# A change to a kernel

A Trainium2 kernel in raw Bass. Each change is traced through the code before it is run; then its result is given, and at the end why.

## The inputs

From the reference program:

~~~python
D_MODEL = 2048
BATCH = 1
SEQ = 512
DEPTH = 1
DEC_BATCH = 8
DEC_SEQ = 8
PAST_LEN = 2048
PAGE_SIZE = 128
HEAD_DIM_A = 64
N_HEADS_A = D_MODEL // 128
N_KV_A = N_HEADS_A // 4
GROUP_A = N_HEADS_A // N_KV_A
WINDOW = 128
ATTN_BLOCK = 128
N_HEADS_R = 8
DK_R = D_MODEL // (4 * N_HEADS_R)
DV_R = 2 * DK_R
RET_CHUNK = 128
PEER_HEADS = 8
N_KEYS = 128
N_EXPERTS = N_KEYS * N_KEYS
PEER_TOPK = 16
D_KEY = 256
D_KEY_HALF = D_KEY // 2
PEER_BLOCK = 128
PLE_DIM = 256
ROPE_THETA = 10000.0
EPS = 1e-6
NEG_INF = -1e30
IN_SIZES = (N_HEADS_A * HEAD_DIM_A, N_KV_A * HEAD_DIM_A, N_KV_A * HEAD_DIM_A,
            N_HEADS_R * DK_R, N_HEADS_R * DK_R, N_HEADS_R * DV_R, N_HEADS_R * DV_R,
            D_MODEL, D_MODEL)
IN_COLS = sum(IN_SIZES)
kernel_name = "hybrid_swa_retention_peer_step"
_drawn_inputs = setup_inputs
def setup_inputs(seed: int = 0) -> dict:
    key = jax.random.key(seed)
    ks = jax.random.split(key, 24)
    f = jnp.float32
    nrm = lambda k, shape, s=1.0: jax.random.normal(k, shape, f) * s
    gain = lambda k, shape: 1.0 + 0.02 * jax.random.normal(k, shape, f)
    return {
        "x_prompt": nrm(ks[0], (BATCH, SEQ, D_MODEL)),
        "x_sample": nrm(ks[1], (DEC_BATCH, DEC_SEQ, D_MODEL)),
        "cache_k_win": nrm(ks[2], (DEPTH, DEC_BATCH, WINDOW, N_KV_A, HEAD_DIM_A)),
        "cache_v_win": nrm(ks[3], (DEPTH, DEC_BATCH, WINDOW, N_KV_A, HEAD_DIM_A)),
        "state_ret": nrm(ks[4], (DEPTH, DEC_BATCH, N_HEADS_R, DK_R, DV_R)),
        "p_prompt": nrm(ks[5], (DEPTH, BATCH, SEQ, PLE_DIM)),
        "p_sample": nrm(ks[6], (DEPTH, DEC_BATCH, DEC_SEQ, PLE_DIM)),
        "ln1": gain(ks[7], (DEPTH, D_MODEL)),
        "w_in": nrm(ks[8], (DEPTH, D_MODEL, IN_COLS), D_MODEL ** -0.5),
        "attn_sinks": nrm(ks[9], (DEPTH, N_HEADS_A), 0.5),
        "ln_ret": gain(ks[10], (DEPTH, N_HEADS_R * DV_R)),
        "w_branch_attn": nrm(ks[11], (DEPTH, N_HEADS_A * HEAD_DIM_A, D_MODEL), (N_HEADS_A * HEAD_DIM_A) ** -0.5),
        "w_branch_ret": nrm(ks[12], (DEPTH, N_HEADS_R * DV_R, D_MODEL), (N_HEADS_R * DV_R) ** -0.5),
        "w_out": nrm(ks[13], (DEPTH, D_MODEL, D_MODEL), D_MODEL ** -0.5),
        "ln2": gain(ks[14], (DEPTH, D_MODEL)),
        "w_peer_query": nrm(ks[15], (DEPTH, D_MODEL, PEER_HEADS * D_KEY), D_MODEL ** -0.5),
        "peer_sub_keys": nrm(ks[16], (DEPTH, 2, N_KEYS, D_KEY_HALF), D_KEY_HALF ** -0.5),
        "peer_u": nrm(ks[17], (DEPTH, N_EXPERTS, D_MODEL), D_MODEL ** -0.5),
        "peer_v": nrm(ks[18], (DEPTH, N_EXPERTS, D_MODEL), PEER_HEADS ** -0.5),
        "ln_ple": gain(ks[19], (DEPTH, D_MODEL)),
        "w_ple_gate": nrm(ks[20], (DEPTH, D_MODEL, D_MODEL), D_MODEL ** -0.5),
        "w_ple_proj": nrm(ks[21], (DEPTH, PLE_DIM, D_MODEL), PLE_DIM ** -0.5),
        "ln_final": gain(ks[22], (D_MODEL,)),
    }
def setup_inputs(seed=0):
    import zlib
    import numpy as np
    out = dict(_drawn_inputs(seed))
    spreads = {}
    factors = {'attn_sinks': 31.979, 'ln_ret': 11.412, 'ln_ple': 200.0, 'ln_final': 22.543, 'ln2': 9.599}
    for name, (base, spread) in spreads.items():
        noise = np.random.default_rng([zlib.crc32(name.encode()), seed]).standard_normal(out[name].shape)
        drawn = base * np.exp(spread * noise) if base else spread * noise
        out[name] = __import__('jax').numpy.asarray(drawn.astype(out[name].dtype))
    for name, factor in factors.items():
        out[name] = (out[name] * factor).astype(out[name].dtype)
    return out
~~~

## The kernel

This version passes the check below. Parts that the changes do not touch are left out, as marked.

~~~python
from contextlib import ExitStack, contextmanager
import numpy as np
import concourse.bass as bass
from concourse import mybir
F32 = mybir.dt.float32
F32R = mybir.dt.float32r
U32 = mybir.dt.uint32
ALU = mybir.AluOpType
ACT = mybir.ActivationFunctionType
AX = mybir.AxisListType
P = 128
D = 2048
KD = D // P
NP_TOK, NB_S, NS_S = 512, 8, 8
T = NP_TOK + NB_S * NS_S
# ... lines 16 to 20 left out
PH, NK, TOPK = 8, 128, 16
# ... lines 22 to 29 left out
N_SPILL = 40
# ... lines 31 to 33 left out
B_Q = B_O + KD * 2
B_U = B_Q + KD * 2
NCHUNK = NK
GRP = 4
NG = NCHUNK // GRP
GT = 32
NGT = T // GT
NPRE = NG
PRE = NPRE * GRP
TX = 64
TG = P + TX
XS = TX // NG
GR_X = 4 + XS
NK_G = GR_X * NG
TD = T - TG
ND = TD // GT
UA = 24
UG = 4 * ND
# ... lines 52 to 54 left out
NV = 8 * NG
SKIP = NV
SGRP = 2 * GRP
NS = NG // 2
# ... lines 59 to 64 stand in the diff
A_O = A_BR + 2 * KD
A_Q = A_O + KD
A_PG = A_Q + KD
# ... lines 68 to 80 left out
        self.eng, self.sem, self.n, self.loops = eng, sem, 0, []
    def did(self, ins):
        ins.then_inc(self.sem, 1)
        self.n += 1
    def wait(self, back=0):
        v = self.n - back
        for reg, per in self.loops:
            v = reg * per + v
        self.eng.wait_ge(self.sem, v)
# ... lines 90 to 98 left out
def at_step(base, loops, scale=1):
    v = base
    for reg, per in loops:
        v = reg * (per * scale) + v
    return v
def halves(ap):
    return ap.rearrange("p (a b) -> p a b", a=2)
def build(nc, d, o):
    ctx = ExitStack()
    with ctx:
        base = (nc.sbuf_base + 63) // 64 * 64
        limit = base + nc.sbuf_bytes_remaining - 64
        def at(name, shape, dt, offset):
            size = 4
            for s in shape[1:]:
                size *= s
            assert offset % 4 == 0 and base + offset + size <= limit, (name, offset, size, limit - base)
            return nc.alloc_sbuf_tensor_at(name, shape, dt, offset=base + offset)
        def run(start, *items):
            out = []
            for name, shape, dt in items:
                out.append(at(name, shape, dt, start))
                size = 4
                for s in shape[1:]:
                    size *= s
                start += (size + 31) // 32 * 32
            return out, start
        TB = T * 4
        (raw, whi, wlo), e = run(0, ("w_raw", [P, 2, 8, P], F32), ("w_hi", [P, 2, 8, P], F32R),
                                 ("w_lo", [P, 2, 8, P], F32R))
        (ones, ident, iota, lns, ln_ret, sink_q, nsink_q, sink_r, nsink_r, sub_k, cdec, rms_m, rstd), e = run(
            e, ("ones", [P, P], F32), ("ident", [P, P], F32), ("iota", [P, P], F32),
            ("lns", [P, 4, KD], F32), ("ln_ret_c", [P, HR], F32), ("sink_q", [P, 8, 2], F32),
            ("nsink_q", [P, 8, 2], F32), ("sink_r", [P, 1], F32), ("nsink_r", [P, 1], F32),
            ("sub_k", [P, 2, NK], F32), ("cdec", [P, 2, 4], F32), ("rms_m", [P, T], F32), ("rstd", [P, T], F32))
        gsp = at("gsp", [P, 2, T], F32, e - 2 * TB)
        rA = e
        rX = rA
        rM = rA + KD * TB
# ... lines 138 to 153 left out
        (kb, vr_s), _ = run(rT, ("kb", [P, NB_S, P], F32), ("vr_s", [P, DVR], F32))
        (spill, stg), _ = run(rA + 34 * TB, ("spill", [P, 2, T], F32), ("stg", [P, 2, T], F32))
        (att, s_prompt, mkd), _ = run(
            rA + 36 * TB, ("att", [P, 2, 2, P], F32), ("s_prompt", [P, 4, P], F32), ("mkd", [P, HR, NB_S], F32))
# ... lines 158 to 161 left out
        (cross, intra, qs), _ = run(rZ, ("cross", [P, 4, 192], F32), ("intra", [P, HR, P], F32),
                                    ("qs", [P, NB_S, 2, 4 * NS_S], F32))
# ... lines 164 to 170 left out
        (ck, cv, mask_c), _ = run(rR, ("ck", [P, 2, 2, P], F32), ("cv", [P, 2, 256], F32), ("mask_c", [P, P], F32))
        s0 = [at(f"s0_{t}", [P, NB_S, P], F32, offset) for t, offset in enumerate((rK, rS, rS + 4096, rR))]
        (gn_sq, head_h), _ = run(rZ, ("gn_sq", [P, 2, T], F32), ("head_h", [P, HR, HR], F32))
# ... lines 174 to 180 left out
        (br_t,), _ = run(rZ, ("br_t", [P, 3, T], F32))
        (qf, work, tv, ti, wv, wi, comb, hot, bv, bi, bab, bf, gij, gmx), e = run(
            rM, ("qf", [P, 2, T], F32), ("work", [P, TT, NK], F32), ("tv", [P, TT, 16, TOPK], F32),
            ("ti", [P, TT, 16, TOPK], F32), ("wv", [P, TT, TOPK], F32), ("wi", [P, TT, TOPK], U32),
            ("comb", [P, PH, 256], F32), ("hot", [P, P, TOPK], F32), ("bv", [P, TT, PH, TOPK], F32), ("bi", [P, P], U32),
            ("bab", [P, 2, P], U32), ("bf", [P, 2, P], F32), ("gij", [P, TT, 3, P], F32),
            ("gmx", [P, TT, PH], F32))
        rT_I = rH - 2656
        assert e <= rT_I
        (row_i, act_i, g_sel, sel_x, tok, tok_x, part), e = run(
            rT_I, ("row_i", [P, NG, GR_X], U32), ("act_i", [P, NG, GR_X], U32), ("g_sel", [P, NG, GR_X], F32), ("sel_x", [P, TX], F32),
            ("tok", [P, 1], F32), ("tok_x", [P, 1], F32), ("part", [P, 1], F32))
        assert e <= rH
        (gij_t, oh_cur, oh_j), _ = run(
            rZ, ("gij_t", [P, T, 3], F32), ("oh_cur", [P, 2, GT, 3], F32), ("oh_j", [P, 2, 4, P], F32R))
        (g_st, oh_i, oh_hi), e = run(rM, ("g_st", [P, 2, NK, GT], F32), ("oh_i", [P, 2, 4, 2, P], F32R),
                                     ("oh_hi", [P, 2, GT], F32R))
        assert e <= rT_I
# ... lines 199 to 207 stand in the diff
            ("rows", [P, GR_X - 1, D], F32), ("acc", [P, D], F32))
        assert e <= rZ
# ... lines 210 to 216 stand in the diff
        v_block = v_rows.rearrange("(n k p) (j m c) -> n j m p k c", k=GRP, p=P, j=8, m=2)
        w_value = d["w"][W_V:W_V + NV].rearrange("(n j) p (m k c) -> n j m p k c", j=8, m=2, k=GRP)
        def v_place(b):
            return W_V + 16 * (b // 16) + 8 * (b % 2) + b % 16 // 2
        act_flat = d["asp"].rearrange("c p (t o) -> (c p t) o", o=1)
# ... lines 222 to 224 left out
        (proj, sg, rms2, rstd2), _ = run(rM, ("proj", [P, KD, T], F32), ("sg", [P, 2, T], F32),
                                         ("rms2", [P, T], F32), ("rstd2", [P, T], F32))
        p_hi = at("p_hi", [P, 2, T], F32R, rZ + 4 * TB)
        p_raw, p_lo = at("p_raw", [P, 2, T], F32, rR), at("p_lo", [P, 2, T], F32R, rR)
        PS = ctx.enter_context(nc.psum_tensor("PS", [P, 8, 512], F32))
# ... lines 230 to 245 left out
        S = {n: ctx.enter_context(nc.semaphore("s_" + n)) for n in names}
        s_raw = [S["raw0"], S["raw1"]]
        s_hi, s_lo, s_used, s_free_a, s_free_b = S["hi"], S["lo"], S["used"], S["free_a"], S["free_b"]
        block = ctx.enter_context(nc.Block())
        @block.sync
        def _(sp):
            def loads(b0, b1, skip=0):
                with sp.Fori(0, (b1 - b0) // 2) as i:
                    for u in range(2):
                        sp.wait_ge(s_lo, i * 2 + (b0 + u - 1))
# ... lines 256 to 261 left out
            def gates_in(g):
                u = g % 2
                if g == G_PUT:
                    sp.wait_ge(S["g_ev"], 8 * ND + 2)
                    for q in range(2):
                        sp.wait_ge(S[f"gput{q}"], 16 * (ND // 2))
                if g >= G_PUT + 2:
                    sp.wait_ge(S["fuc"], GRP * (g - 1 - G_PUT))
                sp.dma_start(gates[:, u].rearrange("p b i t -> p b (i t)"),
                              d["g_scr"][0:ND, :, GRP * g:GRP * (g + 1)].rearrange("b j i t -> j b (i t)")
                              ).then_inc(S[f"fgc{u}"], 16)
            def fused_in(g):
                if g:
# ... lines 275 to 290 stand in the diff
            loads(2, B_U + 2 * GATES_AT[0] + 2)
            for t in range(GATES_AT[0], NCHUNK - 1):
                for q in range(2):
                    load(B_U + 2 * t + 2 + q)
                if t in GATES_AT:
                    gates_in(G_PUT + GATES_AT.index(t))
                if t in FUSE_AT:
                    fused_in(FUSE_AT.index(t))
# ... lines 299 to 305 stand in the diff
            sp.wait_ge(s_used, B_PG)
            for b in range(2, 4):
                value_load(b)
# ... lines 309 to 327 stand in the diff
                sp.dma_start(raw[:, u].rearrange("p m c -> p (m c)"), d["w"][B_PG + SKIP + u]).then_inc(s_raw[u], 16)
            loads(B_PG + 2, N_BLOCKS, SKIP)
            for n in range(KD // 2):
                sp.wait_ge(S["yd"], 2 * n + 2)
                sp.dma_start(o["y"][:, 2 * n:2 * n + 2], x[:, 2 * n:2 * n + 2]).then_inc(S["out"], 16)
            sp.wait_ge(S["out"], 16 * (KD // 2))
            sp.wait_ge(S["win_out"], 32)
            sp.wait_ge(S["kv_out"], 32)
            sp.wait_ge(S["sp_out"], 16)
            for u in range(2):
                sp.wait_ge(S[f"spill{u}"], 16 * (N_SPILL // 2))
                sp.wait_ge(S["s0_out"], 64)
        @block.gpsimd
        def _(pool):
# ... lines 342 to 383 left out
            def gates(p):
# ... lines 385 to 432 left out
            for u in range(2):
                pool.wait_ge(S[f"spill{u}"], 16 * (N_SPILL // 2))
# ... lines 435 to 446 left out
            pool.dma_start(x[:], d["xT"]).then_inc(S["x_again"], 16)
            def split(b, loops=()):
# ... lines 449 to 463 stand in the diff
                with pool.Fori(0, n // 2) as i:
                    for u in range(2):
                        put(t0 + u, [i])
            puts(0, UA)
            with pool.Fori(0, ND // 2) as i:
                for u in range(2):
                    for c in range(4):
                        put(UA + 4 * u + c, [i], 4)
# ... lines 472 to 506 stand in the diff
            for g in range(NG):
                for i in range(GR_X):
# ... lines 509 to 512 left out
            def add_square(r, k):
# ... lines 514 to 516 left out
                nc.gpsimd.tensor_tensor(ss[:], ss[:], sq4[:, k % 4], ALU.add).then_inc(S["ssq"], 1)
# ... lines 518 to 522 left out
        def _(act):
            def split(b, loops=()):
                act.wait_ge(s_raw[b % 2], at_step(16 * (b // 2 + 1), loops, 8))
                if b >= 2:
                    act.wait_ge(s_used, at_step(b - 1, loops))
                nc.scalar.activation(whi[:, b % 2], raw[:, b % 2], ACT.Copy).then_inc(s_hi, 1)
# ... lines 529 to 743 left out
            def plain(t, loops=(), per=2):
                bl = [(r, 2 * per) for r in loops]
                split(B_U + 2 * t + 2, bl)
                split(B_U + 2 * t + 3, bl)
                gelu_out(t, [(r, per // 2) for r in loops])
# ... lines 749 to 764 left out
            with act.Fori(0, ND // 2 - 1) as i:
                for c in range(8):
                    plain(UA + 8 + c, [i], 8)
                    relay(i * 4 + c // 2, 6 + c % 2)
# ... lines 769 to 783 stand in the diff
                if b >= 4:
                    act.wait_ge(S["v_used"], at_step(b - 3, bl))
                elif b < 2:
                    act.wait_ge(s_used, B_PG - 1 + b)
                nc.scalar.activation(v_slot(b)[1], v_slot(b)[0], ACT.Copy).then_inc(S["v_hi"], 1)
            for t in range(UA + UG, NCHUNK - 1):
                plain(t)
                if t - UA - UG < len(late):
# ... lines 792 to 815 stand in the diff
                act.wait_ge(S["v_used"], NV - 3 + u)
                nc.scalar.activation(whi[:, u], raw[:, u], ACT.Copy).then_inc(s_hi, 1)
            def square(r, k):
# ... lines 819 to 823 left out
                    act.wait_ge(S["ssq"], (KD - 1) * r + max(k - 4, 0))
                    dst = sq4[:, k % 4]
# ... lines 826 to 832 stand in the diff
                    split(B_PG + 1 + (k + 1) // 4)
            split(B_PG + 6)
# ... lines 835 to 837 left out
            def sigmoid(t):
                act.wait_ge(s_free_b, N_SPILL + NCHUNK + t + 1)
                nc.scalar.activation(sg[:, t % 2], sg[:, t % 2], ACT.Sigmoid).then_inc(S["sgm"], 1)
            def squared_and_weighed(t):
# ... lines 842 to 844 left out
                nc.scalar.activation(x[:, t], x[:, t], ACT.Copy, scale=lns[:, 3, t:t + 1]).then_inc(S["xl"], 1)
# ... lines 846 to 858 left out
        def _(dve):
            ch = Chain(dve, S["chain"])
            v = nc.vector
            def split(b, loops=()):
                dve.wait_ge(s_hi, at_step(b + 1, loops))
                v.tensor_tensor(wlo[:, b % 2], raw[:, b % 2], whi[:, b % 2].bitcast(F32), ALU.subtract
                                ).then_inc(s_lo, 1)
# ... lines 866 to 1208 left out
            def add_output(j):
# ... lines 1210 to 1212 left out
                xt = halves(x[:, j])
# ... lines 1214 to 1235 left out
            def query(t, loops=()):
                bl, tl = [(r, 4) for r in loops], [(r, 2) for r in loops]
# ... lines 1238 to 1344 left out
                              ).then_inc(S["trf_g"], 1)
            dve.wait_ge(S["trf_g"], TT)
# ... lines 1347 to 1360 stand in the diff
            for r, tt, first in fix:
                ch.did(v.tensor_scalar(tok[r], part[r], float(first), None, ALU.add))
                ch.did(v.scalar_tensor_tensor(f_sel[r, :, 0:4], four(gij[r, tt, 1]), float(NK), four(gij[r, tt, 2]),
                                              ALU.mult, ALU.add))
            for r in parts:
# ... lines 1366 to 1376 stand in the diff
                u = b % 2
                if n == 0 and b >= 2:
                    dve.wait_ge(S[f"gput{u}"], at_step(16 * (b // 2), [(r, 16) for r in loops]))
                both = PS[:, 2 * (n % 2):2 * (n % 2) + 2].rearrange("p b (q r i) -> p (b q) i r", q=2, r=2)
                v.tensor_reduce(g_st[:, u, :, 4 * n:4 * n + 4].rearrange("p i q -> p q i"), both, axis=AX.X,
                                op=ALU.add).then_inc(S["g_ev"], 1)
            def one_hots(b, loops=()):
# ... lines 1384 to 1391 left out
                for n in range(8):
                    dve.wait_ge(S["g_mm"], at_step(8 * b + n + 1, l8))
# ... lines 1394 to 1409 left out
            dve.sem_inc(S["g_ev"], 2)
# ... lines 1411 to 1415 left out
            for n in (6, 7):
                dve.wait_ge(S["g_mm"], 8 * ND + n - 5)
                gate_out(ND - 1, n)
            dve.wait_ge(S["oh"], TD // 4)
# ... lines 1420 to 1452 stand in the diff
            turns = [(s, i) for s in range(NS)
                     for i in ((7, 8, 9, 10, 11, 12, 13) if s == 0 else
                               (1, 2, 3, 4, 5, 6, 7, 8, 9, 10, 11, 12, 13) if s < 6 else
                               (1, 2, 3, 4, 5, 6, 8, 9, 10, 11, 12, 13))]
# ... lines 1457 to 1462 stand in the diff
                        for m in range(2):
                            if m == 0:
# ... lines 1465 to 1472 stand in the diff
                    if not last or i < 13:
                        value_low(16 * s + i + 3)
                    if (s, i) in turns:
                        n = turns.index((s, i))
                        if n % GR_X == 0:
                            picked(n // GR_X)
                        axpy(n)
                    if last and i == 13:
                        dve.wait_ge(S["p"], 16)
                        for q in range(2):
# ... lines 1483 to 1505 stand in the diff
                    v.tensor_tensor(xt, xt, src[:, :, c], ALU.add).then_inc(S["gx"], 1)
            def projected(n):
                q, m = n // 4, n % 4
                if m < 3:
                    dve.wait_ge(S["vt"], 8 * NS + 3 * q + m + 1)
# ... lines 1511 to 1513 left out
            def low_part(k):
                dve.wait_ge(S["hhi"], 4 * KD + k + 1)
                v.scalar_tensor_tensor(h_lo[:, k], x[:, k], lns[:, 2, k:k + 1], h_hi[:, k].bitcast(F32), ALU.mult,
                                       ALU.subtract).then_inc(S["h_done"], 1)
            def root(r):
# ... lines 1519 to 1521 left out
                if r == 2:
                    split(B_PG + 7)
                dve.wait_ge(S["rt"], 3 if r == 2 else 5)
# ... lines 1525 to 1534 stand in the diff
                    low_part((n - 3) // 2)
                if n in (5, 9, 13):
# ... lines 1537 to 1543 left out
            def ple(t, loops=(), more=True):
                bl, tl = [(r, 4) for r in loops], [(r, 2) for r in loops]
                more = more and (t > 0 or loops)
                if more:
                    split(B_PG + 6 + 2 * t, bl)
                dve.wait_ge(s_used, at_step(B_PG + 6 + 2 * t, bl))
                v.tensor_tensor(halves(sg[:, t % 2]), ring_b(t), halves(rstd2[:]), ALU.mult).then_inc(s_free_b, 1)
                if more:
                    split(B_PG + 7 + 2 * t, bl)
                dve.wait_ge(S["sgm"], at_step(t + 1, tl))
# ... lines 1554 to 1567 left out
        def _(pe):
            mm = nc.tensor.matmul
            def tile(dst, w, slot_k, xh, xl, ks, first, last, at=0):
                slot, m, kt = slot_k
                wh = whi[:, slot].rearrange("p (m k) c -> p m k c", k=kt)
                wl = wlo[:, slot].rearrange("p (m k) c -> p m k c", k=kt)
# ... lines 1574 to 1908 left out
            def query(t, loops=()):
                pe.wait_ge(s_free_a, at_step(A_Q + t - 1, [(r, 2) for r in loops]))
                if t == 0:
                    for s in range(2):
                        pe.wait_ge(s_lo, B_Q + s + 1)
                        for k in range(8):
                            pe.wait_ge(S["h_done"], 2 * KD + 8 * s + k + 1)
                            ins = tile(ring_a(0), None, (s, 0, 8), h_hi, h_lo, [8 * s + k], s + k == 0, s * k == 7,
                                       at=k)
# ... lines 1918 to 1941 left out
            def plain(t, loops=()):
                pe.wait_ge(s_free_b, at_step(N_SPILL + t - 1, [(r, 2) for r in loops]))
                full_tile(ring_b(t), B_U + 2 * t, h_hi, h_lo, [(r, 4) for r in loops], None if t or loops else 3 * KD)
# ... lines 1945 to 1962 left out
            with pe.Fori(0, UG // 2) as i:
                for c in range(2):
                    t = UA + c
                    pe.wait_ge(s_free_b, i * 2 + (N_SPILL + t - 1))
                    for s in range(2):
                        pe.wait_ge(s_lo, i * 4 + (B_U + 2 * t + s + 1))
                        for k in range(8):
                            ins = tile(ring_b(t), None, (s, 0, 8), h_hi, h_lo, [8 * s + k], s + k == 0, s * k == 7,
                                       at=k)
# ... lines 1972 to 1977 left out
                            pe.wait_ge(S["g_ev"], i * 4 + (n + 1))
                            for q in range(4):
# ... lines 1980 to 1990 stand in the diff
                        pe.wait_ge(S["v_free"], at_step(KD * s + 2 * j - 6, tl))
                    elif j == 2:
                        pe.wait_ge(s_free_b, N_SPILL + NCHUNK)
                    for k in range(SGRP):
                        b = 16 * s + 2 * j + k // GRP
                        if k % GRP == 0:
                            pe.wait_ge(S["v_lo"], at_step(b + 1, bl))
                        if j == 0:
                            pe.wait_ge(S["a_rdy"], at_step(SGRP * s + k + 1, [(r, SGRP * n) for r, n in loops]))
# ... lines 2000 to 2018 stand in the diff
                    ins = pe.transpose(PS[:, 4 + q, f * P:(f + 1) * P], acc[:, (4 * q + f) * P:(4 * q + f + 1) * P],
                                       ident[:])
                ins.then_inc(S["gx_t"], 1)
            for f in range(KD):
                ins = mm(PS[:, 2 + f * TX // 512, f * TX % 512:f * TX % 512 + TX], acc_x[:, f * P:(f + 1) * P], sel_x[:], start=True, stop=True)
            ins.then_inc(S["gx_t"], 1)
# ... lines 2025 to 2030 left out
            for q in range(4):
                pe.wait_ge(s_lo, B_PG + q + 1)
# ... lines 2033 to 2039 stand in the diff
            pe.wait_ge(s_free_a, A_PG + KD)
            pe.wait_ge(S["ssq"], 3 * (KD - 1))
            summed(ss[:])
            full_tile(ring_b(1), B_PG + 6, h_hi, h_lo)
            with pe.Fori(1, KD // 2) as i:
                for u in range(2):
                    pe.wait_ge(s_free_b, i * 2 + (N_SPILL + NCHUNK + u - 1))
# ... lines 2047 to 2098 left out
def kernel(**inputs):
# ... lines 2100 to 2118 left out
    def feature_major(a, b, k):
        both = np.concatenate([a.reshape(-1, k * P), b.reshape(-1, k * P)])
# ... lines 2121 to 2142 left out
    d["asp"] = nc.dram_tensor("act_scr", (PRE, P, T), F32, kind="Internal").ap()
    d["g_scr"] = nc.dram_tensor("gate_scr", (NGT, P, NK, GT), F32, kind="Internal").ap()
# ... lines 2145 to 2157 left out
~~~

## The check

Each version is built for the chip and then run in the instruction-level simulator with its race detector on. The run must end, and the outputs must be finite and agree with the reference within bounds. A version can fail by a data race, a semaphore race, a deadlock, NaN or inf, wrong values, a read of memory that it has not written, or a refusal by the build. The simulator fills memory that was never written with NaN and refuses most reads of bytes that still belong to an earlier tile. The race detector takes semaphore waits and drains, with what follows from them, as order. Queue order serves between TensorE's matmuls and transposes, except in the row-tile case below; on another engine it does not order a compute instruction's write after an earlier compute instruction's read, whatever the distance. It also counts as data races, when nothing orders them, two engines on one PSUM bank and 32-partition quadrant, reads included; two matmuls from different row tiles of one tiling mode into one bank and quadrant; and two Pool instructions in which different Q7 cores both read or both write the same 16 partitions, the cores being counted from each operand's start partition. A wait on an engine's compute instruction covers its earlier compute instructions. Most reads of SBUF or PSUM bytes last written under another tensor's name are refused, padding included.

## Change 1, to the kernel above

~~~diff
--- before.py
+++ after.py
@@ -59,6 +59,10 @@
 NVT = KD * NS
 G_PUT = (UA + UG) // GRP + 1
 T_PUT = GRP * G_PUT
+TY = 32
+TN = TD - TY
+SY = 12
+Y_AT = [SGRP * SY + 2 + 3 * n // 4 for n in range(TY)]
 FUSE_AT = [T_PUT - 2 + round(2.7 * g) for g in range(G_PUT)]
 GATES_AT = [T_PUT - 3] + [GRP * g - 3 for g in range(G_PUT + 1, NG)]
 A_IN, A_BR = 0, N_FEAT
@@ -199,9 +203,9 @@
         (a_hi, a_lo, acc_x, row_x), e = run(rM, ("a_hi", [P, SGRP, TD], F32R), ("a_lo", [P, SGRP, TD], F32R),
                                             ("acc_x", [P, D], F32), ("row_x", [P, D], F32))
         assert e <= rT_I
-        (fu_a, fu_g, gates), e = run(rM + (2 * SGRP - 1) * TD * 4, ("fu_a", [P, GRP, TD], F32),
-                                     ("fu_g", [P, ND, GRP, GT], F32), ("gates", [P, 2, ND, GRP, GT], F32))
-        assert e <= rT_I
+        (fu_a, fu_g, gates), e = run(rM + 2 * SGRP * TD * 4 + 2 * D * 4 - (ND * GT + 2 * TN) * GRP * 4, ("fu_a", [P, GRP, TN], F32),
+                                     ("fu_g", [P, ND - 1, GRP, GT], F32), ("gates", [P, 2, ND, GRP, GT], F32))
+        assert e <= rT_I and (ND * GT + 2 * TN) * GRP * 4 <= 2 * D * 4 + TD * 4
         (gl,), _ = run(rZ, ("gl", [P, 2, GRP, TD], F32))
         (raw2, whi2, wlo2, rows, acc), e = run(
             rH, ("v_raw", [P, 2, 8, P], F32), ("v_hi", [P, 2, 8, P], F32R), ("v_lo", [P, 2, 8, P], F32R),
@@ -210,7 +214,14 @@
         rE = rZ + 7 * TB
         assert rZ + 2 * GRP * TD * 4 <= rE
         (a_el, a_sel), _ = run(rE, ("a_el", [P, NK_G], F32), ("a_sel", [P, NK_G], F32))
-        (f_one, f_sel), _ = run(rE, ("f_one", [P, P], F32), ("f_sel", [P, NG, GR_X], F32))
+        (f_one, f_sel), e = run(rE, ("f_one", [P, P], F32), ("f_sel", [P, NG, GR_X], F32))
+        assert e <= rE + 2 * NK_G * 4
+        (row_iy, act_iy, g_y, a_el_y, a_sel_y, sel_y, f_y, tok_y), _ = run(
+            rE + 2 * NK_G * 4, ("row_iy", [P, TY], U32), ("act_iy", [P, TY], U32), ("g_y", [P, TY], F32),
+            ("a_el_y", [P, TY], F32), ("a_sel_y", [P, TY], F32), ("sel_y", [P, TY], F32), ("f_y", [P, 2, TY], F32),
+            ("tok_y", [P, 1], F32))
+        rows_y = at("rows_y", [P, 2, D], F32, rM)
+        sum_y = at("sum_y", [P, D], F32, rM + 2 * SGRP * TD * 4 + D * 4)
         def row_buf(i):
             return rows[:, i] if i < GR_X - 1 else row_x[:]
         v_rows = nc.dram_tensor("v_rows", (NK * NK, D), F32, kind="Internal").ap()
@@ -275,16 +286,17 @@
                     sp.wait_ge(S["fst"], 16 * g)
                 for q in range(2):
                     sp.wait_ge(S[f"asp{q}"], 16 * (2 * g + 2))
-                sp.dma_start(fu_a[:], d["asp"][GRP * g:GRP * (g + 1), :, 0:TD].rearrange("c p t -> p c t")
+                sp.dma_start(fu_a[:], d["asp"][GRP * g:GRP * (g + 1), :, 0:TN].rearrange("c p t -> p c t")
                               ).then_inc(S["fgl"], 16)
                 sp.dma_start(fu_g[:].rearrange("p b i t -> p b (i t)"),
-                              d["g_scr"][0:ND, :, GRP * g:GRP * (g + 1)].rearrange("b j i t -> j b (i t)")
+                              d["g_scr"][0:ND - 1, :, GRP * g:GRP * (g + 1)].rearrange("b j i t -> j b (i t)")
                               ).then_inc(S["fgl"], 16)
             def load(b):
                 sp.wait_ge(s_lo, b - 1)
                 sp.dma_start(raw[:, b % 2].rearrange("p m c -> p (m c)"), d["w"][b]).then_inc(s_raw[b % 2], 16)
-            def gated_inputs(g, u, loops=()):
-                sp.dma_start(gl[:, u], d["asp"][bass.ds(at_step(GRP * g, [(r, SGRP * n) for r, n in loops]), GRP), :, 0:TD]
+            def gated_inputs(g, u, loops=(), w=TD):
+                sp.dma_start(gl[:, u, :, 0:w],
+                             d["asp"][bass.ds(at_step(GRP * g, [(r, SGRP * n) for r, n in loops]), GRP), :, 0:w]
                              .rearrange("c p t -> p c t")).then_inc(S[f"gl{u}"], 16)
             for u in range(2):
                 sp.dma_start(raw[:, u].rearrange("p m c -> p (m c)"), d["w"][u]).then_inc(s_raw[u], 16)
@@ -299,7 +311,7 @@
                 if t == NCHUNK - 5:
                     sp.wait_ge(S["fst"], 16 * 2)
                     for g in range(2):
-                        gated_inputs(g, g)
+                        gated_inputs(g, g, w=TN)
             for b in range(2):
                 sp.wait_ge(s_lo, B_PG + b - 1)
                 value_load(b)
@@ -309,19 +321,21 @@
             sp.wait_ge(S["fst"], 16 * G_PUT)
             for u in range(2):
                 sp.wait_ge(S[f"asp{u}"], 16 * (PRE // 2))
-            def values(s, loops=(), more=True):
+            def values(s, loops=(), more=True, w=TD):
                 bl = [(r, 16 * n) for r, n in loops]
                 for i in range(16):
                     if more and i in (2, 6):
                         u = i // 4
                         sp.wait_ge(S["a_rdy"], at_step(SGRP * s + GRP * (u + 1), [(r, SGRP * n) for r, n in loops]))
-                        gated_inputs(2 * s + 2 + u, u, loops)
+                        gated_inputs(2 * s + 2 + u, u, loops, w)
                     b = 16 * s + i + 4
                     if more or i < 12:
                         sp.wait_ge(S["v_lo"], at_step(b - 3, bl))
                         value_load(b, loops)
-            with sp.Fori(0, NS - 1) as i:
-                values(0, [(i, 1)])
+            with sp.Fori(0, SY - 1) as i:
+                values(0, [(i, 1)], w=TN)
+            with sp.Fori(0, NS - SY) as i:
+                values(SY - 1, [(i, 1)])
             values(NS - 1, more=False)
             for u in range(2):
                 sp.wait_ge(S["v_lo"], NV - 3 + u)
@@ -449,15 +463,12 @@
                 pool.wait_ge(s_hi, at_step(b + 1, loops))
                 nc.gpsimd.tensor_tensor(wlo[:, b % 2], raw[:, b % 2], whi[:, b % 2].bitcast(F32), ALU.subtract
                                         ).then_inc(s_lo, 1)
-            def put(t, loops=(), per=1, more=True, gated=False):
+            def put(t, loops=(), per=1, more=True):
                 bl, tl = [(r, 4 * per) for r in loops], [(r, 2 * per) for r in loops]
                 if more:
                     split(B_U + 2 * t + 2, bl)
                     split(B_U + 2 * t + 3, bl)
-                if gated:
-                    pool.wait_ge(S["fuc"], at_step(t - T_PUT + 1, tl))
-                else:
-                    pool.wait_ge(s_free_b, at_step(N_SPILL + t + 1, tl))
+                pool.wait_ge(s_free_b, at_step(N_SPILL + t + 1, tl))
                 pool.dma_start(d["asp"][at_step(t, tl)], gsp[:, t % 2]).then_inc(S[f"asp{t % 2}"], 16)
             pool.wait_ge(s_lo, B_U + 2)
             def puts(t0, n):
@@ -472,35 +483,56 @@
                     pool.wait_ge(S["g_ev"], i * 16 + (8 * u + 10))
                     pool.dma_start(d["g_scr"][i * 2 + u], g_st[:, u]).then_inc(S[f"gput{u}"], 16)
             puts(UA + UG, T_PUT - UA - UG)
-            with pool.Fori(0, (NCHUNK - 2 - T_PUT) // 2) as i:
-                for u in range(2):
-                    put(T_PUT + u, [i], gated=True)
-            put(NCHUNK - 2, gated=True)
-            put(NCHUNK - 1, more=False, gated=True)
+            def put_gated(t):
+                pool.wait_ge(S["fuc"], t - T_PUT + 1)
+                pool.dma_start(d["asp"][t], gsp[:, t % 2]).then_inc(S[f"asp{t % 2}"], 16)
+            def pick_y(n):
+                pool.indirect_dma_start(a_el_y[:, n:n + 1], None, act_flat[0:SGRP * SY * P * T],
+                                        bass.IndirectOffsetOnAxis(ap=act_iy[:, n].unsqueeze(1), axis=0)
+                                        ).then_inc(S[f"el{2 * n // TY}"], 16)
+            def row_y(n):
+                if n >= 2:
+                    pool.wait_ge(S["axpy"], n - 1)
+                pool.indirect_dma_start(rows_y[:, n % 2], None, v_rows,
+                                        bass.IndirectOffsetOnAxis(ap=row_iy[:, n].unsqueeze(1), axis=0)
+                                        ).then_inc(S[f"row{n % 2}"], 16)
+            for t in range(T_PUT, NCHUNK):
+                put_gated(t)
+                if t == SGRP * SY:
+                    pool.wait_ge(S["index"], 1)
+                    for u in range(2):
+                        pool.wait_ge(S[f"asp{u}"], 16 * SGRP * SY // 2)
+                    pool.wait_ge(S["relaid"], 32 * NV)
+                q = t - SGRP * SY
+                if 0 <= q < 6:
+                    for n in range(8 * q, 8 * q + 8) if q < 2 else range(4 * q + 8, 4 * q + 12):
+                        pick_y(n)
+                for n in range(TY):
+                    if Y_AT[n] == t + 1:
+                        row_y(n)
             def pick(n):
                 pool.indirect_dma_start(a_el[:, n:n + 1], None, act_flat,
                                         bass.IndirectOffsetOnAxis(ap=act_i[:, n // GR_X, n % GR_X].unsqueeze(1), axis=0)
                                         ).then_inc(S[f"el{n // GR_X % 2}"], 16)
             def row(n):
                 if n >= GR_X:
-                    pool.wait_ge(S["axpy"], n - GR_X + 3)
+                    pool.wait_ge(S["axpy"], TY + n - GR_X + 3)
                 pool.indirect_dma_start(row_buf(n % GR_X), None, v_rows,
                                         bass.IndirectOffsetOnAxis(ap=row_i[:, n // GR_X, n % GR_X].unsqueeze(1), axis=0)
                                         ).then_inc(S[f"row{n % GR_X}"], 16)
-            pool.wait_ge(S["index"], 1)
             pool.wait_ge(s_used, B_PG)
             nc.gpsimd.memset(acc[:], 0.0).then_inc(S["axpy"], 1)
             for u in range(2):
                 pool.wait_ge(S[f"asp{u}"], 16 * (PRE // 2))
             for n in range(GR_X):
                 pick(n)
-            pool.wait_ge(S["relaid"], 32 * NV)
             for n in range(GR_X - 1):
                 row(n)
             pool.dma_start(p_raw[:], d["pT"]).then_inc(S["p"], 16)
             pool.wait_ge(S["fst"], 16 * G_PUT)
             pool.wait_ge(S["fuc"], NCHUNK - GRP - T_PUT)
             nc.gpsimd.memset(acc_x[:], 0.0).then_inc(S["axpy"], 1)
+            pool.wait_ge(S["gx_t"], 1)
             row(GR_X - 1)
             for n in range(GR_X, 2 * GR_X):
                 pick(n)
@@ -769,15 +801,15 @@
             late = [(n, j) for n in range(4 * (ND // 2 - 1), N_FEAT) for j in (6, 7)]
             def fused_out(g):
                 act.wait_ge(S["fuz"], GRP * (g + 1))
-                act.dma_start(d["asp"][GRP * g:GRP * (g + 1), :, 0:TD].rearrange("c p t -> p c t"), fu_a[:]
+                act.dma_start(d["asp"][GRP * g:GRP * (g + 1), :, 0:TN].rearrange("c p t -> p c t"), fu_a[:]
                               ).then_inc(S["fst"], 16)
-            def high(c, loops=(), turn=False):
+            def high(c, loops=(), turn=False, w=TD):
                 g, k = c // GRP, c % SGRP
                 if turn:
                     act.wait_ge(S["v_used"], at_step(16 * (c // SGRP) - 1 + k // GRP, [(r, 16 * n) for r, n in loops]))
                 if k % GRP == 0:
                     act.wait_ge(S[f"gl{g % 2}"], at_step(16 * (g // 2 + 1), [(r, 16 * n) for r, n in loops]))
-                nc.scalar.activation(a_hi[:, k], gl[:, g % 2, k % GRP], ACT.Copy).then_inc(S["ahi"], 1)
+                nc.scalar.activation(a_hi[:, k, 0:w], gl[:, g % 2, k % GRP, 0:w], ACT.Copy).then_inc(S["ahi"], 1)
             def value_high(b, loops=()):
                 bl = [(r, 16 * n) for r, n in loops]
                 act.wait_ge(S[f"v_raw{b % 4}"], at_step(16 * (b // 4 + 1), [(r, 4 * n) for r, n in loops], 16))
@@ -792,24 +824,28 @@
                     relay(*late[t - UA - UG])
                 if t - 1 in FUSE_AT:
                     fused_out(FUSE_AT.index(t - 1))
+                if t == NCHUNK - 5:
+                    act.wait_ge(S["axpy"], TY)
                 if t >= NCHUNK - 5:
                     for c in range(2 * (t - NCHUNK + 5), 2 * (t - NCHUNK + 5) + 2):
-                        high(c)
+                        high(c, w=TN)
             value_high(0)
             act.wait_ge(s_used, B_PG)
             gelu_out(NCHUNK - 1)
             value_high(1)
             value_high(2)
-            def values(s, loops=(), more=True):
+            def values(s, loops=(), more=True, w=TD):
                 for i in range(16):
                     if more or i < 13:
                         value_high(16 * s + i + 3, loops)
                     if more and i >= 14:
                         for k in range(GRP):
-                            high(SGRP * (s + 1) + GRP * (i - 14) + k, loops, True)
-            values(0)
-            with act.Fori(0, NS - 2) as i:
-                values(1, [(i, 1)])
+                            high(SGRP * (s + 1) + GRP * (i - 14) + k, loops, True, w)
+            values(0, w=TN)
+            with act.Fori(0, SY - 2) as i:
+                values(1, [(i, 1)], w=TN)
+            with act.Fori(0, NS - SY) as i:
+                values(SY - 1, [(i, 1)])
             values(NS - 1, more=False)
             for u in range(2):
                 act.wait_ge(s_raw[u], 16 * (B_PG // 2 + 1))
@@ -826,7 +862,7 @@
                 nc.scalar.activation(dst, x[:, k], ACT.Square).then_inc(S["sqd"], 1)
             for k in range(KD):
                 if k == 0:
-                    act.wait_ge(S["gx"], 9)
+                    act.wait_ge(S["gx"], 11)
                 nc.scalar.activation(h_hi[:, k], x[:, k], ACT.Copy, scale=lns[:, 2, k:k + 1]).then_inc(S["hhi"], 1)
                 square(2, k)
                 if k in (4, 8, 12, 15):
@@ -1347,14 +1383,19 @@
             fix = ((slice(0, 64), 4, NP_TOK), (slice(64, P), 3, NP_TOK - P))
             parts = [slice(TX * q, TX * q + TX) for q in range(P // TX)]
             src_x = slice(TD % P, TD % P + TX)
+            quarters = [slice(TY * q, TY * q + TY) for q in range(4)]
+            src_y = slice(TN % P, TN % P + TY)
             each = lambda ap: ap.rearrange("p (a b) -> p a b", b=XS)
             four = lambda ap: ap.rearrange("p (a b) -> p a b", b=4)
             ch.did(v.tensor_tensor(f_one[:], iota[:], ident[:], ALU.mult))
             ch.did(v.tensor_reduce(sel_x[:], ident[:].rearrange("p (e t) -> p t e", t=TX), AX.X, ALU.add))
+            ch.did(v.tensor_reduce(sel_y[:], ident[:].rearrange("p (e t) -> p t e", t=TY), AX.X, ALU.add))
             for r, tt, first in fix:
                 ch.did(v.tensor_copy(g_sel[r, :, 0:4], four(gij[r, tt, 0])))
             for r in parts:
                 ch.did(v.tensor_copy(g_sel[r, :, 4:], each(gij[src_x, TD // P, 0, r])))
+            for r in quarters:
+                ch.did(v.tensor_copy(g_y[r], gij[src_y, TN // P, 0, r]))
             ch.wait()
             ch.did(v.tensor_reduce(part[:], f_one[:], AX.X, ALU.add))
             ch.wait()
@@ -1366,11 +1407,23 @@
                 ch.did(v.tensor_scalar(tok_x[r], part[r], float(TD - r.start), None, ALU.add))
                 ch.did(v.scalar_tensor_tensor(f_sel[r, :, 4:], each(gij[src_x, TD // P, 1, r]), float(NK),
                                               each(gij[src_x, TD // P, 2, r]), ALU.mult, ALU.add))
+            for r in quarters:
+                ch.did(v.tensor_scalar(tok_y[r], part[r], float(TN - r.start), None, ALU.add))
+                ch.did(v.scalar_tensor_tensor(f_y[r, 0], gij[src_y, TN // P, 1, r], float(NK),
+                                              gij[src_y, TN // P, 2, r], ALU.mult, ALU.add))
             ch.wait()
             ch.did(v.tensor_copy(row_i[:], f_sel[:]))
+            ch.did(v.tensor_copy(row_iy[:], f_y[:, 0]))
+            ch.did(v.tensor_scalar(f_y[:, 1], f_y[:, 0], float(SGRP * SY * P), None, ALU.is_lt))
             ch.wait()
+            ch.did(v.tensor_tensor(f_y[:, 0], f_y[:, 0], f_y[:, 1], ALU.mult))
+            ch.did(v.tensor_tensor(g_y[:], g_y[:], f_y[:, 1], ALU.mult))
+            ch.wait()
+            ch.did(v.tensor_scalar(f_y[:, 0], f_y[:, 0], float(T), tok_y[:], ALU.mult, ALU.add))
             ch.did(v.tensor_scalar(f_sel[:, :, 0:4], f_sel[:, :, 0:4], float(T), tok[:], ALU.mult, ALU.add))
             ch.did(v.tensor_scalar(f_sel[:, :, 4:], f_sel[:, :, 4:], float(T), tok_x[:], ALU.mult, ALU.add))
+            ch.wait()
+            ch.did(v.tensor_copy(act_iy[:], f_y[:, 0]))
             ch.wait()
             v.tensor_copy(act_i[:], f_sel[:]).then_inc(S["index"], 1)
             def gate_out(b, n, loops=()):
@@ -1420,33 +1473,49 @@
             def fused(g):
                 dve.wait_ge(S["fgl"], 32 * (g + 1))
                 for k in range(GRP):
-                    both = fu_a[:, k].rearrange("p (b t) -> p b t", b=ND)
+                    both = fu_a[:, k].rearrange("p (b t) -> p b t", b=ND - 1)
                     v.tensor_tensor(both, both, fu_g[:, :, k], ALU.mult).then_inc(S["fuz"], 1)
             def gated(t):
                 g, k = t // GRP, t % GRP
                 if k == 0:
                     dve.wait_ge(S[f"fgc{g % 2}"], 16 * ((g - G_PUT) // 2 + 1))
                 dve.wait_ge(s_free_b, N_SPILL + t + 1)
-                both = gsp[:, t % 2, 0:TD].rearrange("p (b t) -> p b t", b=ND)
-                v.tensor_tensor(both, both, gates[:, g % 2, :, k], ALU.mult).then_inc(S["fuc"], 1)
-            def low(c, loops=()):
+                b = ND if t >= SGRP * SY else ND - 1
+                both = gsp[:, t % 2, 0:GT * b].rearrange("p (b t) -> p b t", b=b)
+                v.tensor_tensor(both, both, gates[:, g % 2, 0:b, k], ALU.mult).then_inc(S["fuc"], 1)
+            def picked_y(q):
+                c = slice(q * TY // 2, (q + 1) * TY // 2)
+                dve.wait_ge(S[f"el{q}"], 16 * TY // 2)
+                v.tensor_tensor(a_sel_y[:, c], a_el_y[:, c], g_y[:, c], ALU.mult).then_inc(S["a_sel"], 1)
+                dve.wait_ge(S["a_sel"], q + 1)
+            def axpy_y(n):
+                dve.wait_ge(S[f"row{n % 2}"], 16 * (n // 2 + 1))
+                acc_y = PS[:, 0:4].rearrange("p b c -> p (b c)")
+                if n:
+                    dve.wait_ge(S["axpy"], n)
+                    v.scalar_tensor_tensor(acc_y, rows_y[:, n % 2], a_sel_y[:, n:n + 1], acc_y, ALU.mult,
+                                           ALU.add).then_inc(S["axpy"], 1)
+                else:
+                    v.tensor_scalar(acc_y, rows_y[:, 0], a_sel_y[:, 0:1], None, ALU.mult).then_inc(S["axpy"], 1)
+            def low(c):
                 g, k = c // GRP, c % SGRP
-                dve.wait_ge(S["ahi"], at_step(c + 1, [(r, SGRP * n) for r, n in loops]))
-                v.tensor_tensor(a_lo[:, k], gl[:, g % 2, k % GRP], a_hi[:, k].bitcast(F32), ALU.subtract
+                w = TN if c < SGRP * SY else TD
+                dve.wait_ge(S["ahi"], c + 1)
+                v.tensor_tensor(a_lo[:, k, 0:w], gl[:, g % 2, k % GRP, 0:w], a_hi[:, k, 0:w].bitcast(F32), ALU.subtract
                                 ).then_inc(S["a_rdy"], 1)
-            def value_low(b, loops=()):
-                dve.wait_ge(S["v_hi"], at_step(b + 1, [(r, 16 * n) for r, n in loops]))
+            def value_low(b):
+                dve.wait_ge(S["v_hi"], b + 1)
                 q = v_slot(b)
                 v.tensor_tensor(q[2], q[0], q[1].bitcast(F32), ALU.subtract).then_inc(S["v_lo"], 1)
             def picked(g):
-                dve.wait_ge(S[f"el{g % 2}"], 16 * GR_X * (g // 2 + 1))
+                dve.wait_ge(S[f"el{g % 2}"], 16 * TY // 2 + 16 * GR_X * (g // 2 + 1))
                 c = slice(GR_X * g, GR_X * (g + 1))
                 v.tensor_tensor(a_sel[:, c], a_el[:, c], g_sel[:, g], ALU.mult).then_inc(S["a_sel"], 1)
-                dve.wait_ge(S["a_sel"], g + 1)
+                dve.wait_ge(S["a_sel"], g + 3)
             def axpy(n):
                 i = n % GR_X
-                dve.wait_ge(S[f"row{i}"], 16 * (n // GR_X + 1))
-                dve.wait_ge(S["axpy"], n + 2)
+                dve.wait_ge(S[f"row{i}"], 16 * (n // GR_X + 1) + (16 * TY // 2 if i < 2 else 0))
+                dve.wait_ge(S["axpy"], TY + n + 2)
                 dst = acc if i < 4 else acc_x
                 v.scalar_tensor_tensor(dst[:], row_buf(i), a_sel[:, n:n + 1], dst[:], ALU.mult,
                                        ALU.add).then_inc(S["axpy"], 1)
@@ -1457,6 +1526,7 @@
             assert len(turns) == NK_G
             def values(s):
                 last = s == NS - 1
+                w = TN if s < SY else TD
                 for i in range(16):
                     j = i // 2
                     if i % 2:
@@ -1465,8 +1535,8 @@
                                 dve.wait_ge(S["vt"], 8 * s + j + 1)
                             else:
                                 dve.wait_ge(S["v_used"], 16 * s + i + 1)
-                            xt = x[:, 2 * j + m, 0:TD]
-                            v.tensor_tensor(xt, xt, PS[:, (2 * j + m) % 8, 0:TD], ALU.add).then_inc(S["v_free"], 1)
+                            xt = x[:, 2 * j + m, 0:w]
+                            v.tensor_tensor(xt, xt, PS[:, (2 * j + m) % 8, 0:w], ALU.add).then_inc(S["v_free"], 1)
                     if not last and i >= 14:
                         for k in range(GRP):
                             low(SGRP * (s + 1) + GRP * (i - 14) + k)
@@ -1483,23 +1553,43 @@
                             hi_lo(p_raw[:, q], p_hi[:, q], p_lo[:, q]).then_inc(S["p_done"], 1)
                     if last and i >= 14:
                         split(B_PG + i - 14)
-            for t in range(T_PUT - 1, NCHUNK):
-                if t - 1 in FUSE_AT:
-                    fused(FUSE_AT.index(t - 1))
-                if t == NCHUNK - 1:
+            for g in range(G_PUT):
+                if FUSE_AT[g] < T_PUT - 1:
+                    fused(g)
+            dve.wait_ge(s_lo, B_U + 2 * T_PUT + 2)
+            for t in range(T_PUT, NCHUNK):
+                turn = [n for n in range(TY) if Y_AT[n] == t]
+                if t < NCHUNK - 1:
+                    split(B_U + 2 * t + 2)
+                    if t - 1 in FUSE_AT:
+                        fused(FUSE_AT.index(t - 1))
+                    elif len(turn) == 2:
+                        axpy_y(turn.pop(0))
+                    split(B_U + 2 * t + 3)
+                else:
                     dve.wait_ge(S["fst"], 16 * G_PUT)
                     for c in range(SGRP):
                         low(c)
                     value_low(0)
-                if t >= T_PUT:
-                    gated(t)
+                gated(t)
+                for n in turn:
+                    if n % (TY // 2) == 0:
+                        picked_y(2 * n // TY)
+                    axpy_y(n)
+                if t == NCHUNK - 4:
+                    dve.wait_ge(S["axpy"], TY)
+                    v.tensor_copy(sum_y[:], PS[:, 0:4].rearrange("p b c -> p (b c)")).then_inc(S["gx"], 1)
+                if t == NCHUNK - 2:
+                    dve.wait_ge(S["gx_t"], 1)
+                    xt = x[:, :, TN:TD]
+                    v.tensor_tensor(xt, xt, PS[:, 0].rearrange("p (f t) -> p f t", t=TY), ALU.add).then_inc(S["gx"], 1)
             for b in range(1, 3):
                 value_low(b)
             for s in range(NS):
                 values(s)
             dve.wait_ge(S["v_free"], NVT)
             def gathered(q):
-                dve.wait_ge(S["gx_t"], q + 1)
+                dve.wait_ge(S["gx_t"], q + 2)
                 src = PS[:, 4 + q, :].rearrange("p (f t) -> p f t", f=4)
                 for c, t0 in ((slice(64, P), NP_TOK - 64), (slice(0, 64), NP_TOK)):
                     xt = x[:, 4 * q:4 * q + 4, t0:t0 + 64]
@@ -1525,10 +1615,10 @@
                 inverse_root(rstd2, rms2)
             for q in range(4):
                 gathered(q)
-            dve.wait_ge(S["gx_t"], 5)
+            dve.wait_ge(S["gx_t"], 6)
             xt = x[:, :, TD:TD + TX]
             v.tensor_tensor(xt, xt, PS[:, 2:4, :].rearrange("p b (f t) -> p (b f) t", t=TX), ALU.add).then_inc(S["gx"], 1)
-            dve.wait_ge(S["gx"], 9)
+            dve.wait_ge(S["gx"], 11)
             for n in range(KD):
                 projected(n)
                 if n >= 3 and n % 2 == 1:
@@ -1980,11 +2070,17 @@
                                 ins = mm(PS[:, 2 * (n % 2) + q // 2, q % 2 * 256:q % 2 * 256 + 256], oh_j[:, n % 2, q],
                                          oh_i[:, n % 2, q].rearrange("p r i -> p (r i)"), start=True, stop=True)
                             ins.then_inc(S["g_mm"], 1)
-            with pe.Fori(0, (NCHUNK - UA - UG) // 2) as i:
+            with pe.Fori(0, (NCHUNK - 2 - UA - UG) // 2) as i:
                 for u in range(2):
                     plain(UA + UG + u, [i])
-            pe.wait_ge(S["g_ev"], 8 * ND + 2)
-            def values(s, loops=()):
+            pe.wait_ge(S["gx"], 1)
+            for f in range(KD):
+                ins = mm(PS[:, 0, f * TY:(f + 1) * TY], sum_y[:, f * P:(f + 1) * P], sel_y[:], start=True, stop=True)
+            ins.then_inc(S["gx_t"], 1)
+            plain(NCHUNK - 2)
+            plain(NCHUNK - 1)
+            pe.wait_ge(S["gx"], 2)
+            def values(s, loops=(), w=TD):
                 bl, tl = [(r, 16 * n) for r, n in loops], [(r, KD * n) for r, n in loops]
                 for j in range(8):
                     if s or j >= 4:
@@ -2000,19 +2096,21 @@
                         _, wh, wl = v_slot(b)
                         wh = wh.rearrange("p (m k) c -> p m k c", k=GRP)
                         wl = wl.rearrange("p (m k) c -> p m k c", k=GRP)
-                        for r, (w, xx) in enumerate(((wh, a_hi), (wh, a_lo), (wl, a_hi))):
+                        for r, (vw, xx) in enumerate(((wh, a_hi), (wh, a_lo), (wl, a_hi))):
                             for m in range(2):
-                                ins = mm(PS[:, (2 * j + m) % 8, 0:TD], w[:, m, k % GRP], xx[:, k],
+                                ins = mm(PS[:, (2 * j + m) % 8, 0:w], vw[:, m, k % GRP], xx[:, k, 0:w],
                                          start=k + r == 0, stop=k == SGRP - 1 and r == 2)
                                 if r == 2 and m and k % GRP == GRP - 1:
                                     ins.then_inc(S["v_used"], 1)
                                 elif r == 2 and k == SGRP - 1:
                                     ins.then_inc(S["vt"], 1)
-            values(0)
-            with pe.Fori(0, NS - 2) as i:
-                values(1, [(i, 1)])
+            values(0, w=TN)
+            with pe.Fori(0, SY - 1) as i:
+                values(1, [(i, 1)], w=TN)
+            with pe.Fori(0, NS - SY - 1) as i:
+                values(SY, [(i, 1)])
             values(NS - 1)
-            pe.wait_ge(S["axpy"], NK_G + 2)
+            pe.wait_ge(S["axpy"], TY + NK_G + 2)
             for q in range(4):
                 pe.wait_ge(S["v_free"], NVT - 3 + q)
                 for f in range(4):
@@ -2033,7 +2131,7 @@
                 for m in range(4):
                     pe.wait_ge(s_free_a, A_PG + 4 * q + m - 1)
                     if q == 0 and m == 1:
-                        pe.wait_ge(S["gx"], 9)
+                        pe.wait_ge(S["gx"], 11)
                     tile(ring_a(m), None, (q % 2, m, 2), p_hi, p_lo, range(2), True, True
                          ).then_inc(S["vt"] if m < 3 else s_used, 1)
             full_tile(ring_b(0), B_PG + 4, h_hi, h_lo, h0=4 * KD)
~~~

### Trace

**Step 1, the diff in order.**
- Constants: TY=32, TN=352, SY=12. Y_AT gives 32 turns from t=98.
- Layout: fu_a, fu_g and gates move. New tiles row_iy to tok_y sit past rE+2*NK_G*4; rows_y and sum_y sit over rM.
- SP: fused_in and gated_inputs narrow to TN; values splits into two loops.
- Pool: the gated-phase splits go. put_gated, pick_y and row_y arrive, with counts on el0/1, row0/1, axpy, asp and relaid.
- ACT: fused_out and high narrow; a new wait `axpy` >= TY.
- DVE: indices and gates for y, fused on 11 blocks, gated on 11 or 12. New picked_y, axpy_y (PSUM banks 0-3), sum_y copy, x add, and the splits.
- PE: a selecting matmul into bank 0, widths in values, new gx and axpy counts.

**Step 2, space.** fu_a starts at rM+24576+16384-17408 = rM+23552. fu_a takes 5632 bytes, fu_g 5632 and gates 12288, ending at rM+47104. The old end was rM+23040+24576 = rM+47616, so the rT_I assert still holds. The second assert reads 17408 <= 17920. rows_y covers rM to rM+16384; sum_y covers rM+32768 to rM+40960.

**Step 3, index arithmetic.** TN=352 gives tile 2, partitions 96:128. Quarter q holds 32 experts per token, and tok_y = p+352-32q, which is 352..383. The mask `is_lt` 12288 keeps chunks 0..95. Chunks from 96 on are gated with b=12 and multiplied at w=384. Each chunk is therefore counted once for these tokens. Both gij inputs of the scalar_tensor_tensor start at partition 96, so their quadrants agree.

**Step 4, splits moved to DVE.** Does s_lo continue without a gap? Pool's put(75) splits blocks B_U+152 and B_U+153, giving s_lo = B_U+154. DVE waits for `B_U + 2 * T_PUT + 2` = B_U+154, then splits B_U+154. At t=126 it splits B_U+254 and B_U+255. The handover has one writer at a time.

**Step 5, pool picks.** At t=96, q=0 issues n=0..7; q=1 issues 8..15; q=2..5 issue 16..31 by fours. el0 gets 16 DMAs (256) and el1 gets 256. asp must reach 16*48 on each parity for chunks 0..95. put_gated(96) precedes that wait; whether put(94) has fully landed by then depends on gelu_out's slot wait, which is left out.

**Step 6, y rows.** row_y(n) waits `axpy` >= n-1, so axpy_y(n-2) has freed buffer n%2. Pool issues row_y(0) and row_y(1) after put_gated(97). The row waits on DVE are 16*(n//2+1). Those counts fit.

**Step 7, who writes a_sel_y before axpy_y reads it?** Its only writer is picked_y, called from `for n in turn: if n % (TY // 2) == 0: picked_y(2 * n // TY)`. The earlier branch is `elif len(turn) == 2: axpy_y(turn.pop(0))`, with no picked_y inside it.

Y_AT[0] = 98+0 = 98. Y_AT[1] = 98+3//4 = 98. Y_AT[2] = 98+6//4 = 99. At t=98, turn is therefore [0, 1], of length 2.

Is t-1 = 97 in FUSE_AT, which would skip the elif? g=8: round(21.6)=22 gives 96. g=9: round(24.3)=24 gives 98. Value 97 is absent, so the elif is taken.

axpy_y(0) is issued between the two splits of t=98. It waits row0 >= 16, then runs `v.tensor_scalar(acc_y, rows_y[:, 0], a_sel_y[:, 0:1], ...)`. After gated(98), turn is [1] and 1%16 is not 0, so picked_y(0) is not called there either. It is called nowhere. Columns 0..15 of a_sel_y are never written under that name. The index hunk writes g_y, f_y, sel_y and tok_y, but not a_sel_y.

**Step 8, the other half.** n=16: 98+48//4 = 110, and n=17: 98+51//4 = 110, again a pair. t-1 = 109; g=13 gives round(35.1)=35, hence 109, which is in FUSE_AT. The pair stays in turn and picked_y(1) runs. It increments a_sel to 1, then waits `a_sel` >= q+1 = 2. Since picked_y(0) never ran, nothing ahead of that wait supplies the second increment. Picked(0) comes later on the same DVE queue. A hang at t=110 would follow if execution got past t=98.

**Step 9, sum_y overlap.** fu_g covers rM+29184 to rM+34816; gates[:,0] covers rM+34816 to rM+40960. FUSE_AT[18] = 74+49 = 123, so fused(18) reads fu_g on DVE at t=124. The sum_y copy at t=124 then writes rM+32768 onward. The wait on axpy 32 covers only DVE work through axpy_y(31), at t=121. The printed split(B_U+251) and s_free_b waits go back to PE block B_U+249, whose DVE split precedes gated(123). No printed wait covers the reads of fused(18) or gated(123). DVE queue order does not serve for a write after a read, so this is a likely data race. gelu_out's inner waits are left out, and it is met later than t=98.

**Step 10, PE and tail.** PE waits gx >= 1 before overwriting bank 0, so the sum_y copy is complete. The 16 groups of 32 columns fill exactly 512 fp32, one bank, and each is a lone start/stop matmul. gx totals 1+1+8+1 = 11 and gx_t totals 1+4+1 = 6, matching the new waits. row(5) waits gx_t >= 1 before writing row_x over sum_y. These close.

**Step 11, weighing.** Three faults remain: the unwritten a_sel_y read at t=98, the a_sel hang at t=110, and the sum_y overlap at t=124. The first is certain on every schedule, because the Python branches are fixed when the kernel is built. It is also earliest in execution. The bytes hold either NaN fill or an older tensor's data; both make this a read of memory not written under this name. The NaN then entering banks 0-3 is a consequence. The forecast is failure by an unwritten read at axpy_y(0), with the hang as the next candidate.

Verdict before the run: it reads memory that it has not written, or goes out of bounds (chance of passing: 2 in 100).

### Result

The version read memory that it had not written, or went out of bounds.

~~~text
RuntimeError: Attempt to read data for sbuf tensor a_sel_y_169 (id: 126) accessed memory that's potentially conflicting with
  - mask_p_98 (line 120, 
~~~

## Trying a fix

Step 7 found this fault, and the message names its tile: `a_sel_y_169` (id 126) still holds bytes tied to `mask_p_98`; the text is cut there. The repair must put `picked_y` before `axpy_y(0)` on either path, which also closes step 8, and add a wait for step 9's overlap.

~~~diff
--- before.py
+++ after.py
@@ -1490,4 +1490,6 @@
                 dve.wait_ge(S["a_sel"], q + 1)
             def axpy_y(n):
+                if n % (TY // 2) == 0:
+                    picked_y(2 * n // TY)
                 dve.wait_ge(S[f"row{n % 2}"], 16 * (n // 2 + 1))
                 acc_y = PS[:, 0:4].rearrange("p b c -> p (b c)")
@@ -1574,9 +1576,8 @@
                 gated(t)
                 for n in turn:
-                    if n % (TY // 2) == 0:
-                        picked_y(2 * n // TY)
                     axpy_y(n)
                 if t == NCHUNK - 4:
                     dve.wait_ge(S["axpy"], TY)
+                    dve.wait_ge(S["fuc"], t - T_PUT + 1)
                     v.tensor_copy(sum_y[:], PS[:, 0:4].rearrange("p b c -> p (b c)")).then_inc(S["gx"], 1)
                 if t == NCHUNK - 2:
~~~

Both halves of `a_sel_y` are now written and waited for before their first use, so `a_sel` reaches 1 and 2, and `picked(0)` waits for 3. At t=124 the wait for `fuc` at 49 covers `gated(124)` and all earlier Vector reads, `fused(18)` included, before `sum_y` is written. At t=98 the pick now stands between two splits and needs `relaid`, which likely completes by then. Left-out waits of the relays and of `gelu_out` are the main risk, but a pass is favoured. Chance of passing: 76 in 100.

The patched version passed the check.

The run confirms that the version passes; it was not run on a chip. The patch cures the fault: the gated product is now formed before its first use on both paths. A `picked_y(0)` call inside the `elif`, guarded so that it is issued only for n = 0, would have done too; unguarded it would run again for later pairs. The `fuc` wait at 49 also holds the copy for `gated(124)`, whose `gates` slot `sum_y` does not touch, so it gives up that overlap. No run tested this wait alone, so its need is unproven.

## Why change 1 failed

The check's stated rule decides: most reads of bytes last written under another tensor's name are refused, and this one was. Before the change no `a_sel_y` existed, and the older gather was protected by its shape: `picked(n // GR_X)` stands directly before `axpy(n)` on their one path.

A chip would be harmed too (not run). By the code, old bytes would scale the first sixteen rows, and `picked_y(1)` at t=110 would wait for `a_sel` >= 2 with only one increment ahead of it, so Vector would stop.

The trace in hindsight. Step 7 decided it. The result settles step 11's doubt about the bytes: they belonged to an older tensor rather than being NaN fill. Its line that NaN then enters banks 0-3 therefore does not follow: the read was refused, and old bytes need not be NaN. Step 8's hang was not reached; the patched version calls `picked_y(0)` first, so it is gone. Step 9's likely race was not reached either; the patched version orders the `sum_y` copy after `fused(18)` and `gated(123)`, so no run shows whether the race was real. Steps 5 and 9 lean on the left-out inside of `gelu_out`.

To carry over. When a change issues a consumer from two branches, run the build-time schedule for the first index of each group and check that the producer call is emitted on whichever branch takes it.
